# A change to a kernel

A Trainium2 kernel in raw Bass. Each change is traced through the code before it is run; then its result is given, and at the end why.

## The inputs

From the reference program:

~~~python
D_MODEL = 1024
BATCH = 1
SEQ = 2048
DEPTH = 1
DEC_BATCH = 1
DEC_SEQ = 32
PAST_LEN = 1024
CHUNK = 64
PLE_DIM = 256
EPS = 1e-6
N_BRANCH = 3
A_HEAD_DIM = 64
A_HEADS = D_MODEL // 128
A_KV_HEADS = 2
A_WIDTH = A_HEADS * A_HEAD_DIM
A_KV_WIDTH = A_KV_HEADS * A_HEAD_DIM
IDX_HEADS = 4
IDX_DIM = 64
IDX_W_SCALE = (IDX_HEADS * IDX_DIM) ** -0.5
TOPK_MAX = 256
Q_BLOCK = 128
B_WIDTH = D_MODEL // 2
B_GROUPS = 4
B_CHUNK = 128
C_WIDTH = D_MODEL // 2
C_CONV = 31
SPLIT_WIDTHS = (A_WIDTH, A_KV_WIDTH, A_KV_WIDTH, IDX_HEADS * IDX_DIM, IDX_DIM, IDX_HEADS, A_WIDTH,
                2 * B_WIDTH, B_WIDTH, 2 * C_WIDTH, C_WIDTH, N_BRANCH * D_MODEL)
IN_COLS = sum(SPLIT_WIDTHS)
kernel_name = "hybrid_dsa_gmlp_conformer_stream_step"
_drawn_inputs = setup_inputs
def setup_inputs(seed: int = 0) -> dict:
    key = jax.random.key(seed)
    ks = jax.random.split(key, 32)
    f32 = jnp.float32
    def nrm(k, shape, scale):
        return jax.random.normal(k, shape, f32) * scale
    return {
        'x_prompt': nrm(ks[0], (BATCH, SEQ, D_MODEL), 1.0),
        'x_sample': nrm(ks[1], (DEC_BATCH, DEC_SEQ, D_MODEL), 1.0),
        'cache_k': nrm(ks[2], (DEPTH, DEC_BATCH, PAST_LEN, A_KV_HEADS, A_HEAD_DIM), 1.0),
        'cache_v': nrm(ks[3], (DEPTH, DEC_BATCH, PAST_LEN, A_KV_HEADS, A_HEAD_DIM), 1.0),
        'cache_idx_k': nrm(ks[4], (DEPTH, DEC_BATCH, PAST_LEN, IDX_DIM), 1.0),
        'state_conv': nrm(ks[5], (DEPTH, DEC_BATCH, C_CONV - 1, C_WIDTH), 0.5),
        'p_prompt': nrm(ks[6], (DEPTH, BATCH, SEQ, PLE_DIM), 1.0),
        'p_sample': nrm(ks[7], (DEPTH, DEC_BATCH, DEC_SEQ, PLE_DIM), 1.0),
        'norm_g': 1.0 + nrm(ks[8], (DEPTH, D_MODEL), 0.05),
        'w_in': nrm(ks[9], (DEPTH, D_MODEL, IN_COLS), D_MODEL ** -0.5),
        'gmlp_ln_g': 1.0 + nrm(ks[10], (DEPTH, B_WIDTH), 0.05),
        'gmlp_ln_b': nrm(ks[11], (DEPTH, B_WIDTH), 0.02),
        'gmlp_ws': nrm(ks[12], (DEPTH, B_GROUPS, B_CHUNK, B_CHUNK), B_CHUNK ** -0.5),
        'gmlp_bs': 1.0 + nrm(ks[13], (DEPTH, B_GROUPS, B_CHUNK), 0.05),
        'conv_w': nrm(ks[14], (DEPTH, C_CONV, C_WIDTH), C_CONV ** -0.5),
        'conv_b': nrm(ks[15], (DEPTH, C_WIDTH), 0.02),
        'conv_ln_g': 1.0 + nrm(ks[16], (DEPTH, C_WIDTH), 0.05),
        'conv_ln_b': nrm(ks[17], (DEPTH, C_WIDTH), 0.02),
        'w_branch_a': nrm(ks[18], (DEPTH, A_WIDTH, D_MODEL), A_WIDTH ** -0.5),
        'w_branch_b': nrm(ks[19], (DEPTH, B_WIDTH, D_MODEL), B_WIDTH ** -0.5),
        'w_branch_c': nrm(ks[20], (DEPTH, C_WIDTH, D_MODEL), C_WIDTH ** -0.5),
        'w_out': nrm(ks[21], (DEPTH, D_MODEL, D_MODEL), D_MODEL ** -0.5),
        'ple_norm_g': 1.0 + nrm(ks[22], (DEPTH, D_MODEL), 0.05),
        'w_ple_gate': nrm(ks[23], (DEPTH, D_MODEL, D_MODEL), D_MODEL ** -0.5),
        'w_ple': nrm(ks[24], (DEPTH, PLE_DIM, D_MODEL), PLE_DIM ** -0.5),
        'final_norm_g': 1.0 + nrm(ks[25], (D_MODEL,), 0.05),
    }
def setup_inputs(seed=0):
    import zlib
    import numpy as np
    out = dict(_drawn_inputs(seed))
    spreads = {}
    factors = {'gmlp_ln_b': 2.758,
     'gmlp_bs': 6.35,
     'conv_b': 8.0,
     'conv_ln_g': 5.398,
     'conv_ln_b': 26.67,
     'ple_norm_g': 23.915,
     'cache_k': 3.47}
    for name, (base, spread) in spreads.items():
        noise = np.random.default_rng([zlib.crc32(name.encode()), seed]).standard_normal(out[name].shape)
        drawn = base * np.exp(spread * noise) if base else spread * noise
        out[name] = __import__('jax').numpy.asarray(drawn.astype(out[name].dtype))
    for name, factor in factors.items():
        out[name] = (out[name] * factor).astype(out[name].dtype)
    return out
~~~

## The kernel

This version passes the check below. Parts that the changes do not touch are left out, as marked.

~~~python
from contextlib import ExitStack
import numpy as np
import concourse.bass as bass
import concourse.mybir as mybir
from concourse.alu_op_type import AluOpType as ALU
F32 = mybir.dt.float32
F32R = mybir.dt.float32r
BF16 = mybir.dt.bfloat16
I32 = mybir.dt.int32
I16 = mybir.dt.int16
U16 = mybir.dt.uint16
U8 = mybir.dt.uint8
ACT = mybir.ActivationFunctionType
AX = mybir.AxisListType
P = 128
D = 1024
KD = D // P
SEQ, DEC, PAST = 2048, 32, 1024
TILES = SEQ // P + 1
DT = TILES - 1
# ... lines 21 to 23 left out
HD = 64
HEADS, KVH, IH = 8, 2, 4
# ... lines 26 to 44 left out
        self.eng, self.sem, self.base, self.n = eng, sem, 0, 0
# ... lines 46 to 54 left out
    vec = steps.eng
# ... lines 56 to 58 left out
    for _ in range(3):
# ... lines 60 to 79 left out
def f32(ap):
    return ap.bitcast(F32)
def at(t, n=P):
    return slice(t * n, min((t + 1) * n, TOK)) if isinstance(t, int) else bass.ds(t * n, n)
def real(t):
    return DEC if isinstance(t, int) and t == DT else P
# ... lines 86 to 135 left out
def attended_keys(t):
    return PAST + DEC if t == DT else P * (t + 1)
def queries_by_head(c):
    return c.T_dram[S_Q:S_Q + 4].rearrange("s q t -> (s q) t").rearrange("(h d) t -> d h t", d=HD)
def parts(keys):
    n = -(-keys // 512)
    w = -(-keys // (64 * n)) * 64
    return [(a, min(w, keys - a)) for a in range(0, keys, w)]
# ... lines 144 to 149 left out
    before = sum(len(scores_in(i, x)) for i in range(FIRST_SCORE[0], j + 1) for x in range(len(SPANS)) if (i, x) < (j, b))
# ... lines 151 to 188 left out
        self.fills, self.make, self.add = fills, make, add
def stage_select(c):
    nc, sb = c.nc, Sbuf(c.nc, c.after_convolve)
# ... lines 192 to 246 left out
        for t, _ in LOADED[:KEYS]:
# ... lines 248 to 372 left out
        do(vec.scalar_tensor_tensor(out=distance[:], in0=distance[:], scalar=-1.0, in1=distance[:], op0=ALU.mult, op1=ALU.max))
        without_search(0)
        without_search(1)
        for what, t, _ in PLAN:
# ... lines 377 to 396 left out
    nc, sb = c.nc, Sbuf(c.nc, c.after_convolve)
# ... lines 398 to 420 left out
    own_steps, parts = S("g_steps"), S("g_parts")
# ... lines 422 to 424 left out
    turned, copied, measured, normed, mixed, mix_read, multiplied, gated = (
        S("g_" + n) for n in ("turned", "copied", "measured", "normed", "mixed", "mix_read", "multiplied", "gated"))
    v_stored = c.normed_v_stored
    cols = lambda i: slice(PAIRS[i][0] * P, min((PAIRS[i][-1] + 1) * P, TOK))
# ... lines 429 to 620 left out
        for i, tiles in enumerate(PAIRS):
# ... lines 622 to 644 left out
    early, sb = Sbuf(nc, c.after_convolve), Sbuf(nc, c.after_project)
# ... lines 646 to 649 left out
    keys = c.scores_at + (6 * SEQ + 512) * 4
# ... lines 651 to 672 left out
    KEPT = CW_SPAN - 3 * P
# ... lines 674 to 694 left out
        dst, src = c.B_dram[2].rearrange("s q t -> q s t"), y[x % YS]
# ... lines 696 to 809 left out
        end = (j * len(SPANS) + b + 1) * KD - first_slice
# ... lines 811 to 844 left out
        dst = y[x % YS]
# ... lines 846 to 877 left out
        self.keys, self.first_queries, self.second_queries, self.rest_of_keys = keys, first_queries, second_queries, rest_of_keys
        self.split_first, self.split_second, self.values = split_first, split_second, values
def attend_loads(c):
    NV, HALF = PAST // P + 1, DT // 2
    row = lambda h, col: Sbuf(c.nc, c.scores_at + (h * SEQ + col) * 4)
    c.vraw = [row(1, 512)("a_vraw0", [P, HALF, P]), row(0, SEQ - HALF * P)("a_vraw1", [P, HALF, P])]
    c.vsraw = row(3, SEQ - NV * P)("a_vsraw", [P, NV, P])
    sb = row(6, 512)
    c.kraw = kraw = [sb(f"a_kraw{g}", [P, FIRST_KEYS]) for g in range(KVH)]
    c.kraw_rest = [row(4 + g, 512)(f"a_krest{g}", [P, SEQ - FIRST_KEYS]) for g in range(KVH)]
    sb = row(7, SEQ - NV * P)
    c.new_k = [sb(f"a_newk{g}", [P, DEC]) for g in range(KVH)]
    qs_second = c.qs_second = sb("a_qssecond", [P, HEADS, P], F32R)
    sb = Sbuf(c.nc, c.j_w_at)
    q_first = sb("a_qfirst", [P, HEADS, P])
    sb = Sbuf(c.nc, c.j_whi1_at + 2048)
    k_first = c.k_first = [[sb(f"a_kfirst{x}{g}", [P, P], F32R) for x in range(2)] for g in range(KVH)]
    c.nd_first = nd_first = Sbuf(c.nc, c.j_whi1_at)("a_ndfirst", [P, P])
    qs = c.qs_first = Sbuf(c.nc, c.j_wlo1_at)("a_qsfirst", [P, HEADS, P], F32R)
# ... lines 897 to 940 left out
def stage_convolve(c):
    nc, sb = c.nc, Sbuf(c.nc, c.after_project)
# ... lines 943 to 945 left out
    zeros, ones = sb("v_zeros", [P, LEFT]), sb("v_ones", [P, LEFT])
# ... lines 947 to 963 left out
    MADE, ADDED = CONV, CONV - 1
# ... lines 965 to 977 left out
        first = x * CW_SPAN - LEFT
# ... lines 979 to 983 left out
        for buf, slot, between in ((a, S_GA, stateT[:, s, :]), (g, S_GG, ones[:])):
# ... lines 985 to 991 left out
        for dst, src in pieces:
# ... lines 993 to 1003 left out
        for dst, src in pieces:
# ... lines 1005 to 1050 left out
        for row, name, n in ((0, "conv_w", CONV), (CONV, "conv_b", 1), (CONV + 1, "conv_ln_g", 1), (CONV + 2, "conv_ln_b", 1)):
# ... lines 1052 to 1072 left out
def stage_trunk(c):
    nc = c.nc
    sb = Sbuf(nc, c.after_hT)
# ... lines 1076 to 1088 left out
    NS, NAT = PAST + DEC, HD + IH
# ... lines 1090 to 1094 left out
    S, E = c.sem, c.early_sem
# ... lines 1096 to 1107 left out
    R = [ib(f"i_r{r}", [P, 512]) for r in range(4)]
# ... lines 1109 to 1115 left out
    g_full, squared, normed, turned, hi_done, lo_done = (E("n_" + n) for n in ("g_full", "squared", "normed", "turned", "hi", "lo"))
# ... lines 1117 to 1138 left out
        following = GROUPS[b + 1] if b + 1 < len(GROUPS) else range(0)
# ... lines 1140 to 1209 left out
        units = select.sync(sp, gmlp.load_v)
# ... lines 1211 to 1215 left out
        def low(j):
            pool.wait_ge(w_hi_done, j + 1)
            pool.tensor_tensor(w_lo[j % 2][:], w_raw[:], f32(w_hi[j % 2][:]), ALU.subtract).then_inc(w_lo_done, 1)
# ... lines 1219 to 1457 left out
        for _ in range(8):
# ... lines 1459 to 1488 left out
        def low(t):
            vec.wait_ge(hi_done, t + 1)
            vec.tensor_tensor(c.hT_lo[:, :, at(t)], pT[turn_bank(t)][:, :, 0:real(t)], f32(c.hT_hi[:, :, at(t)]), ALU.subtract
                              ).then_inc(lo_done, 1)
# ... lines 1493 to 1506 left out
        for b, tiles in enumerate(GROUPS[1:], 1):
# ... lines 1508 to 1517 left out
        for dst, src in ((slice(0, PAST), cacheT), (slice(PAST, NS), new_ik[:])):
# ... lines 1519 to 1525 left out
        for g, (tiles, bank) in enumerate(IW_GROUPS):
# ... lines 1527 to 1566 left out
HIGHEST = 3.0e38
class Actions:
    def __init__(self, start=None, turned=None, unit=None, scored=None, head=None, weigh=None, finish=None, end=None):
        nothing = lambda *_: None
        self.start, self.turned, self.unit, self.head = start or nothing, turned or nothing, unit or nothing, head or nothing
        self.weigh, self.finish, self.end = weigh or nothing, finish or nothing, end or nothing
        self.scored = scored or nothing
ORDER = [0, 3, 4, 1, 5, 2] + list(range(6, TILES))
def stage_attend(c):
    nc, sb = c.nc, Sbuf(c.nc, c.first)
    NS, NV, HALF = PAST + DEC, PAST // P + 1, DT // 2
    merge_buffers(c)
    QK, PT, PO = 3, (3, 4, 7), (5, 6)
    RING, KEPT = len(PT), 4
# ... lines 1581 to 1584 left out
    nd = [sb(f"a_nd{p}", [P, SEQ]) for p in range(2)]
# ... lines 1586 to 1588 left out
    L = [scores(f"a_l{h}", [P, SEQ]) for h in range(HEADS)]
    q2, qs, cache = [sb("a_q20", [P, HEADS, P])], [sb("a_qs0", [P, HEADS, P], F32R)], []
    pT_hi = [sb(f"a_pthi{v}", [P, 512], F32R) for v in range(KEPT)]
    pT_lo = [sb(f"a_ptlo{v}", [P, 512], F32R) for v in range(KEPT)]
    za = [sb(f"a_za{p}", [HD, HEADS, P]) for p in range(2)]
    oa = [sb(f"a_oa{p}", [HD, HEADS, P]) for p in range(2)]
    o_low = sb("a_olow", [HD, 512])
    factor = [sb(f"a_factor{g}", [HD, 512]) for g in range(KVH)]
# ... lines 1597 to 1602 stand in the diff
    second.at = c.j_wlo1_at - 4096
    qs.append(second("a_qs1", [P, HEADS, P], F32R))
    cache.append(second("a_cache1", [P, PAST // P, 2, HD]))
# ... lines 1606 to 1612 stand in the diff
    values_full, newk_full, vs_full, cache_full = S("a_values_full"), S("a_newk_full"), S("a_vs_full"), S("a_cache_full")
    cache_turned, cache_hi, cache_ready = S("a_cache_turned"), S("a_cache_hi"), S("a_cache_ready")
    hi_made, operands, late_steps, late_ready = S("a_hi_made"), S("a_operands"), S("a_late_steps"), S("a_late_ready")
    nd_full, q_full, za_full, q_hi, q_ready, o_done, stored = (
        [S(f"a_{n}{p}") for p in range(2)] for n in ("nd_full", "q_full", "za_full", "q_hi", "q_ready", "o_done", "stored"))
    qk_full = S("a_qk_full")
    qk_read = [S(f"a_qk_read{b}") for b in range(QK)]
    po_read, rs_stored, factor_full = ([S(f"a_{n}{g}") for g in range(KVH)] for n in ("po_read", "rs_stored", "factor_full"))
    mark = S("a_mark")
    rs_cleared, rs_made = S("a_rs_cleared"), S("a_rs_made")
    exp_done, rs_ready, pt_full, pt_hi, o_copied, factor_made = (
        S("a_" + n) for n in ("exp_done", "rs_ready", "pt_full", "pt_hi", "o_copied", "factor_made"))
    pt_free = [S(f"a_pt_free{u}") for u in range(RING)]
    pv_used = [S(f"a_pv_used{v}") for v in range(KEPT)]
    class Group:
        def __init__(self, n):
            self.n, self.i, self.g = n, n // KVH, n % KVH
# ... lines 1630 to 1635 stand in the diff
        return i // 2 - 1
    groups = [Group(n) for n in range(TILES * KVH)]
    CACHE_GROUPS, TRUNK_CLEARED_IN = range(20, 24), 12
    units = ring = keys = 0
# ... lines 1640 to 1651 stand in the diff
        group.cached = None
        if group.n in CACHE_GROUPS:
            u = ring % RING
            group.cached = (group.n - CACHE_GROUPS[0], u, in_slot[u], ring)
            in_slot[u], ring = in_slot[u] + 1, ring + 1
    last_prompt = groups[KVH * DT - 1]
# ... lines 1658 to 1664 stand in the diff
        window = [(older, x) for x in range(max(0, len(older.tiles) - FREE, kept(older) - 1), len(older.tiles))]
        window += [(previous, x) for x in range(kept(previous))]
        for n, unit in enumerate(group.units):
            beside, x = window[n * len(window) // len(group.units)]
            beside.due[x].append((group, unit))
# ... lines 1670 to 1675 stand in the diff
                e.unit(group, unit)
        for group in groups[:KVH]:
            for h in group.heads:
                e.head(group, h)
        for group in groups:
            following = groups[group.n + 1] if group.n + 1 < len(groups) else None
            e.start(group)
            for x in range(len(group.tiles)):
                e.turned(group, x)
                if x == min(1, len(group.tiles) - 1) and group.n:
                    e.finish(groups[group.n - 1])
                for scored, unit in group.due[x][0:1]:
                    e.unit(scored, unit)
                e.scored(group, x, following)
                for scored, unit in group.due[x][1:]:
                    e.unit(scored, unit)
                e.weigh(group, x, following)
                for scored, h in group.exponentials[x]:
# ... lines 1694 to 1699 stand in the diff
            t, p, n = ORDER[i], i % 2, splits_of_queries(i)
            if n:
                sp.wait_ge(q_ready[p], n)
            doubled(sp, q2[p][:, :, 0:real(t)], queries_by_head(c)[:, :, at(t)], q_full[p])
        def load_distances(i):
# ... lines 1705 to 1711 stand in the diff
                sp.wait_ge(factor_made, KVH * (i - 1))
            sp.dma_start(za[p][:, :, 0:real(t)], gates_of(t)).then_inc(za_full[p], 16)
        def share(group):
            g, i = group.g, group.i
            sp.wait_ge(rs_ready, group.n + 1)
# ... lines 1717 to 1723 stand in the diff
            sp.dma_start(factor[g][:], RS_dram[g].rearrange("h q -> (h q)").partition_broadcast(HD)).then_inc(factor_full[g], 16)
        def store(i):
            p = i % 2
            sp.wait_ge(o_done[p], (i // 2) * KVH + KVH)
            sp.dma_start(c.B_dram[0].rearrange("s q t -> (s q) t").rearrange("(h d) t -> d h t", d=HD)[:, :, at(ORDER[i])],
                         oa[p][:, :, 0:real(ORDER[i])]).then_inc(stored[p], 16)
# ... lines 1730 to 1738 left out
        for i in range(TILES):
            first, second = groups[KVH * i:KVH * i + KVH]
# ... lines 1741 to 1750 stand in the diff
                load_gates(i + 1)
# ... lines 1752 to 1754 left out
            if i == 0:
                for g in range(KVH):
                    doubled(sp, new_k[g][:], c.T_dram[S_K, g * HD:(g + 1) * HD, SEQ:SEQ + DEC], newk_full)
                sp.dma_start(vsraw[:, 0:NV - 1, :], c.I["cache_v"].rearrange("(t q g) d -> q t (g d)", q=P, g=KVH)).then_inc(vs_full, 16)
# ... lines 1759 to 1763 left out
            if i == DT - 2:
                sp.wait_ge(cache_turned, len(CACHE_GROUPS))
                sp.wait_ge(q_ready[1], splits_of_queries(DT - 1) + 1)
                sp.dma_start(c.m_o_raw[0][:], c.m_o_rows(0)).then_inc(c.m_o_full[0], 16)
            if i == DT - 1:
# ... lines 1769 to 1778 stand in the diff
        def split(i):
            p, n = i % 2, splits_of_queries(i)
# ... lines 1781 to 1801 stand in the diff
            pool.wait_ge(newk_full, 64)
            pool.wait_ge(vs_full, 32)
            zero = c.zero[0:rows]
            if len(src.shape) == 3:
                zero = zero.unsqueeze(2)
            pool.tensor_tensor(hi, src, zero.to_broadcast(list(src.shape)), ALU.add).then_inc(late_steps, 1)
# ... lines 1808 to 1825 stand in the diff
                c.wait_for_outputs(pool)
                c.wait_for_last_output(pool)
                c.wait_for_swish(pool)
                c.clear(pool, c.trunk_numbers)
# ... lines 1830 to 1833 left out
            if group.n:
                gate(groups[group.n - 1])
                end(groups[group.n - 1])
            if group is last_prompt:
# ... lines 1838 to 1846 stand in the diff
    for x in range(2):
        if x:
            splits += [(k_hi[g][:, FIRST_KEYS:], k_lo[g][:, FIRST_KEYS:], krest[g][:], (c.rest_full[g], 32)) for g in range(KVH)]
# ... lines 1850 to 1855 stand in the diff
    FIRST_KEYS_SPLIT, FIRST_VALUES_SPLIT, KEYS_SPLIT, VALUES_SPLIT = 1, 3, 5, 7
    late_splits = [(ks_hi[g][:, PAST:], ks_lo[g][:, PAST:], new_k[g][:], P) for g in range(KVH)]
    for g in range(KVH):
        for rows, tiles in ((P, slice(0, NV - 1)), (DEC, slice(NV - 1, NV))):
            dst = v_s[0:rows, tiles, g, :]
# ... lines 1861 to 1864 left out
    def cached_keys(x):
        g, half = divmod(x, 2)
        cols = slice(half * 512, half * 512 + 512)
        return g, range(4 * half, 4 * half + 4), ks_hi[g][:, cols], ks_lo[g][:, cols]
    def tensor(pe):
        def turn(group, x):
            kt, w, u, nu, nk, n, _ = group.tiles[x]
            if x == 0 and group.n == 0:
# ... lines 1873 to 1883 stand in the diff
            g, tiles, _, _ = cached_keys(x)
            pe.wait_ge(cache_full, 64)
            pe.wait_ge(pt_free[u], nu)
            for r, t in enumerate(tiles):
                last = pe.transpose(c.psum[:, PT[u], r * P:(r + 1) * P], cache[g][:, t].rearrange("q u d -> q (u d)"), c.ident[:])
            last.then_inc(pt_full, 1)
# ... lines 1890 to 1892 left out
        def unit(group, unit):
            h, s, a, w, b, nb, n = unit
            if group.i == 0:
                (hi, lo), q = c.k_first[group.g], c.qs_first
            else:
# ... lines 1898 to 1904 stand in the diff
                    c.wait_for_banks_read(pe, QK - 1)
                if group.i == 1:
                    c.wait_for_second_queries(pe)
                if group.i > 1:
                    pe.wait_ge(q_ready[group.p], splits_of_queries(group.i) + 1)
# ... lines 1910 to 1913 left out
                if group.t == DT:
                    pe.wait_ge(late_ready, len(late_splits))
# ... lines 1916 to 1923 stand in the diff
            v = v_s if group.t == DT else v_p
            pe.wait_ge(pt_free[u], nu + 1)
            if x + RING < tiles:
                turn(group, x + RING)
            if x == 0 and group.i:
                pe.wait_ge(po_read[g], group.i)
            if x == 0 and group.i == 0:
# ... lines 1931 to 1938 stand in the diff
                for y in range(min(2, len(following.tiles))):
                    if x == max(0, tiles - 2 + y):
                        turn(following, y)
        in_order(Actions(start=start, unit=unit, weigh=weigh))
    def scalar(act):
        def high(n):
            hi, _, src, (sem, count) = splits[n]
# ... lines 1946 to 1954 left out
        def head(group, h):
            n = group.keys
            for b, nb in {unit[4]: unit[5] for unit in group.units if unit[0] == h}.items():
                act.wait_ge(qk_read[b], nb + 1)
            lowest = len(parts(n)) - 1
            act.activation(L[h][:, 0:n], L[h][:, 0:n], ACT.Exp, bias=lows[:, h, lowest:lowest + 1], scale=-1.0,
                           accum_out=sums[:, h:h + 1]).then_inc(exp_done, 1)
        def turned(group, x):
            kt, w, u, nu, nk, n, number = group.tiles[x]
# ... lines 1964 to 1982 stand in the diff
            vec.wait_ge(hi_made, n + 1)
            vec.tensor_tensor(lo, src, f32(hi), ALU.subtract).then_inc(operands, 1)
# ... lines 1985 to 1989 left out
        def unit(group, unit):
# ... lines 1991 to 1994 left out
# ... lines 1995 to 2023 stand in the diff
            vec.transpose(rsT[group.g][:], rs[:]).then_inc(rs_ready, 1)
        def low(group, x):
            kt, w, u, nu, nk, n, number = group.tiles[x]
# ... lines 2027 to 2033 stand in the diff
                low(group, 0)
            if x == 1 and len(group.tiles) > 2:
                low(group, 2)
        def scored(group, x, following):
            ahead = x + 2 if x else 1
# ... lines 2039 to 2047 stand in the diff
                _, _, hi, lo = cached_keys(x)
                vec.tensor_tensor(lo, c.psum[:, PT[u], :], f32(hi), ALU.subtract).then_inc(pt_free[u], 1)
                vec.wait_ge(pt_free[u], nu + 1)
# ... lines 2051 to 2062 stand in the diff
        elif n in PT:
            eng.wait_ge(pt_free[PT.index(n)], in_slot[PT.index(n)])
        else:
            eng.wait_ge(po_read[PO.index(n)], TILES)
    c.wait_for_bank = wait_for_bank
    _, _, _, _, last_use, _, last_number = groups[-1].tiles[-1]
    c.weighed = lambda eng: eng.wait_ge(pv_used[last_number % KEPT], last_use + 1)
    c.attended = (stored[0], 16 * (DT // 2 + 1)), (stored[1], 16 * (DT // 2))
    return Programs(sync=sync, scalar=scalar, vector=vector, tensor=tensor, gpsimd=gpsimd)
MERGED = [(span, b) for span in range(len(SPANS)) for b in (1, 2, 0)]
def merge_buffers(c):
    nc, sb = c.nc, Sbuf(c.nc, c.first)
    c.m_weights = [(sb(f"m_whi{x}", [P, 4, D], F32R), sb(f"m_wlo{x}", [P, 4, D], F32R)) for x in range(3)]
# ... lines 2076 to 2081 left out
    rows = Sbuf(nc, c.scores_at)
    c.m_rows = [rows(f"m_row{r}", [P, D]) for r in range(KD)]
    c.m_after_rows = rows.at
# ... lines 2085 to 2090 stand in the diff
    c.m_o_rows = lambda s: c.B_dram[MERGED[s][1], :, :, MERGED[s][0] * SPAN:(MERGED[s][0] + 1) * SPAN].rearrange("s q t -> q s t")
def split_input(c, pool, s):
    u, zeros = s % 2, c.zero[:].unsqueeze(1).to_broadcast([P, 4, SPAN])
    pool.wait_ge(c.m_o_full[u], 16 * (s // 2 + 1))
    pool.tensor_tensor(c.m_o_hi[u][:], c.m_o_raw[u][:], zeros, ALU.add).then_inc(c.m_o_hi_done, 1)
    pool.wait_ge(c.m_o_hi_done, s + 1)
    pool.tensor_tensor(c.m_o_lo[u][:], c.m_o_raw[u][:], f32(c.m_o_hi[u][:]), ALU.subtract).then_inc(c.m_o_lo_done, 1)
def stage_merge(c):
    nc = c.nc
    sb = Sbuf(nc, c.m_after_weights)
# ... lines 2101 to 2109 left out
    sb = Sbuf(nc, c.m_after_rows)
# ... lines 2111 to 2114 left out
    S = c.sem
# ... lines 2116 to 2120 left out
    cols = lambda s: slice(MERGED[s][0] * SPAN, (MERGED[s][0] + 1) * SPAN)
# ... lines 2122 to 2151 left out
    def tensor(pe):
        for s in range(STEPS):
# ... lines 2154 to 2160 stand in the diff
            w_hi, w_lo = weights[x]
# ... lines 2162 to 2170 left out
                last.then_inc(product, 1)
# ... lines 2172 to 2178 stand in the diff
                act.copy(weights[x][0][:, k, :], rows[4 * (x - 1) + k][:]).then_inc(hi_done, 1)
# ... lines 2180 to 2187 left out
    def vector(vec):
        def low(x, k):
            vec.wait_ge(hi_done, 4 * (x - 1) + k + 1)
            vec.tensor_tensor(weights[x][1][:, k, :], rows[4 * (x - 1) + k][:], f32(weights[x][0][:, k, :]), ALU.subtract
                              ).then_inc(lo_done, 1)
# ... lines 2193 to 2196 left out
        for s, (span, b) in enumerate(MERGED):
            x = s % 3
            for n in range(8):
# ... lines 2200 to 2204 left out
                dst = merged[:, n, :] if x == 0 else tmp[n % 2][:, :]
# ... lines 2206 to 2219 left out
def stage_finish(c):
# ... lines 2221 to 2225 left out
    sb = Sbuf(nc, c.m_o1_at)
# ... lines 2227 to 2230 left out
    sb = Sbuf(nc, c.m_merged_at)
# ... lines 2232 to 2235 left out
    sb = Sbuf(nc, c.m_o0_at)
    wg_lo += [sb(f"f_wglo{k}", [P, D], F32R) for k in range(4, KD)]
    assert sb.at <= c.scores_at
    sb = Sbuf(nc, c.m_gates_at)
# ... lines 2240 to 2244 left out
    sb = Sbuf(nc, c.m_after_gates)
# ... lines 2246 to 2253 left out
    sb = Sbuf(nc, c.scores_at + 3 * D * 4)
# ... lines 2255 to 2259 left out
    S = c.sem
# ... lines 2261 to 2298 left out
    def low(vec, n):
        vec.wait_ge(w_hi_done, n + 1)
        vec.tensor_tensor(WEIGHTS[n][2], WEIGHTS[n][3][:], f32(WEIGHTS[n][1]), ALU.subtract).then_inc(w_lo_done, 1)
# ... lines 2302 to 2326 left out
        def three(bank, lhs_hi, lhs_lo, w_hi, w_lo, ks, row_ready=None, halves=range(2)):
# ... lines 2328 to 2390 left out
        zeros = c.zero[:].unsqueeze(1).to_broadcast([P, KD, P])
# ... lines 2392 to 2485 left out
        def end(t):
            p = t % 2
            vec.wait_ge(sig_done, t + 1)
            vec.wait_ge(ple_product, t + 1)
            do(vec.tensor_tensor(sig[:], pair(b_ple), sig[:], ALU.mult))
            vec.tensor_tensor(x[p][:], x[p][:], sig[:], ALU.add).then_inc(summed, 1)
            vec.wait_ge(last_squared, t + 1)
            root(1)
            if t == 0:
                vec.wait_ge(fing_full, 16)
            vec.scalar_tensor_tensor(out=y[p][:], in0=x[p][:], scalar=rstd[:], in1=fin_g[:], op0=ALU.mult,
                                     op1=ALU.mult).then_inc(finished[p], 1)
# ... lines 2498 to 2532 left out
        vec.scalar_tensor_tensor(out=y[p][:], in0=x[p][:], scalar=rstd[:], in1=fin_g[:], op0=ALU.mult, op1=ALU.mult).then_inc(finished[p], 1)
# ... lines 2534 to 2547 left out
def build(nc, I, O, stages=None):
    with ExitStack() as ctx:
# ... lines 2550 to 2553 left out
        def sem_of(passing, held, name):
            held.append(passing.enter_context(nc.semaphore(name)))
# ... lines 2556 to 2573 left out
        c.sem = lambda name: sem_of(c.passing, c.held, name)
# ... lines 2575 to 2578 left out
        c.psum = ctx.enter_context(nc.psum_tensor("psum", [P, 8, 512], F32))
        sb = Sbuf(nc, (nc.sbuf_base + 31) // 32 * 32)
        c.ident = sb("ident", [P, P])
        c.zero = sb("zero", [P, 1])
# ... lines 2583 to 2592 left out
        c.scale = sb("scale", [P, HEADS // 2])
        c.first = sb.at = (sb.at + 127) // 128 * 128
# ... lines 2595 to 2597 left out
        c.scores_at = nc.sbuf_usable_end // 256 * 256 - HEADS * SEQ * 4
        c.Y_dram = nc.dram_tensor("Y_dram", [4, P, CONVS], F32).ap()
        c.ND_dram = nc.dram_tensor("ND_dram", [TILES, P, SEQ], F32).ap()
        c.M_dram = nc.dram_tensor("M_dram", [KD, P, TOK], F32).ap()
        c.B_dram = nc.dram_tensor("B_dram", [3, 4, P, TOK], F32).ap()
        c.SC_dram = nc.dram_tensor("SC_dram", [TILES, P, SEQ], F32).ap()
        c.T_dram = nc.dram_tensor("T_dram", [SLOTS, P, TOK], F32).ap()
        identity_step = c.lasting_sem("identity_step")
        parts = [s(c) for s in (stages or STAGES)]
        block = ctx.enter_context(nc.Block())
# ... lines 2608 to 2639 left out
STAGES = [stage_constants, stage_trunk, stage_release_early, stage_attend, stage_release_trunk, stage_merge, stage_finish]
def kernel(**inputs):
# ... lines 2642 to 2649 left out
    for name, shape in OUTPUTS:
        O[name] = nc.dram_tensor(f"out_{name}", (int(np.prod(shape[:-1])), shape[-1]), F32,
# ... lines 2652 to 2655 left out
~~~

## The check

Each version is built for the chip and then run in the instruction-level simulator with its race detector on. The run must end, and the outputs must be finite and agree with the reference within bounds. A version can fail by a data race, a semaphore race, a deadlock, NaN or inf, wrong values, a read of memory that it has not written, or a refusal by the build. The simulator fills memory that was never written with NaN and refuses most reads of bytes that still belong to an earlier tile. The race detector takes semaphore waits and drains, with what follows from them, as order. Queue order serves between TensorE's matmuls and transposes, except in the row-tile case below; on another engine it does not order a compute instruction's write after an earlier compute instruction's read, whatever the distance. It also counts as data races, when nothing orders them, two engines on one PSUM bank and 32-partition quadrant, reads included; two matmuls from different row tiles of one tiling mode into one bank and quadrant; and two Pool instructions in which different Q7 cores both read or both write the same 16 partitions, the cores being counted from each operand's start partition. A wait on an engine's compute instruction covers its earlier compute instructions. Most reads of SBUF or PSUM bytes last written under another tensor's name are refused, padding included.

## Change 1, to the kernel above

~~~diff
--- before.py
+++ after.py
@@ -1597,6 +1597,7 @@
     lows = sb("a_lows", [P, HEADS, 4])
     sums = sb("a_sums", [P, HEADS])
     rs, rsT = sb("a_rs", [P, 32]), [sb(f"a_rsT{g}", [P, 32]) for g in range(KVH)]
+    slopes = sb("a_slopes", [P, KVH])
     assert sb.at <= c.m_o0_at
     second = Sbuf(nc, c.m_o0_at)
     cache.append(second("a_cache0", [P, PAST // P, 2, HD]))
@@ -1606,7 +1607,7 @@
     q2.append(second("a_q21", [P, HEADS, P]))
     assert second.at <= c.scores_at
     first_rows = [Sbuf(nc, where)(f"m_firstrows{x}", [P, 2, D]) for x, where in enumerate((
-        c.first + 2 * KVH * (SEQ + NS) * 4 + (DT + NV) * KVH * P * 4 + SEQ * 4, c.first + 2 * KVH * (SEQ + NS) * 4))]
+        c.first + 2 * KVH * (SEQ + NS) * 4 + (DT + NV) * KVH * P * 4 + SEQ * 4, c.scores_at + SEQ * 4))]
     RS_dram = nc.dram_tensor("RS_dram", [KVH, HEADS // KVH, P], F32).ap()
     S = c.sem
     own_steps = S("a_steps")
@@ -1630,6 +1631,13 @@
             self.t, self.m, self.p = ORDER[self.i], self.i // 2, self.i % 2
             self.keys = attended_keys(self.t)
             self.heads = range(4 * self.g, 4 * self.g + 4)
+            self.packed = self.t == DT
+            self.buffers = (2 + self.g,) if self.packed else self.heads
+            self.exponentials_before = HEADS * self.i + len(self.buffers) * self.g
+        def blocks(self, kt):
+            return range(kt, min(kt + 4, NV)) if self.packed else (kt,)
+        def columns(self, kt):
+            return P * len(self.blocks(kt)) if self.packed else 4 * P
     def uses(i):
         return i // 2 - (i % 2 == 0)
     def splits_of_queries(i):
@@ -1640,12 +1648,12 @@
     in_slot = [0] * RING
     for group in groups:
         group.units = []
-        for h in group.heads:
+        for h in group.buffers:
             for s, (a, w) in enumerate(parts(group.keys)):
                 group.units.append((h, s, a, w, units % QK, units // QK, units))
                 units += 1
         group.tiles = []
-        for kt in range(-(-group.keys // P)):
+        for kt in range(0, -(-group.keys // P), 4 if group.packed else 1):
             u = ring % RING
             group.tiles.append((kt, min(P, group.keys - kt * P), u, in_slot[u], keys // KEPT, ring, keys))
             in_slot[u], ring, keys = in_slot[u] + 1, ring + 1, keys + 1
@@ -1658,7 +1666,7 @@
     FREE, AHEAD = 3, 4
     for group in groups:
         group.due, group.exponentials = [[] for _ in group.tiles], [[] for _ in group.tiles]
-    for group in groups[KVH:]:
+    for group in groups[KVH:KVH * DT]:
         previous, older = groups[group.n - 1], groups[group.n - 2]
         kept = lambda group: len(group.tiles) - min(4, len(group.tiles) // 2)
         tiles = len(previous.tiles)
@@ -1670,6 +1678,10 @@
             if unit[1] == len(parts(group.keys)) - 1:
                 late = x + AHEAD if beside is previous else max(0, x + AHEAD - len(beside.tiles))
                 previous.exponentials[min(late, tiles - 1)].append((group, unit[0]))
+    for n, (group, unit) in enumerate((group, unit) for group in groups[KVH * DT:] for unit in group.units):
+        last_prompt.due[2 * n].append((group, unit))
+        if unit[1] == len(parts(group.keys)) - 1:
+            last_prompt.exponentials[2 * n + AHEAD].append((group, unit[0]))
     def in_order(e):
         for group in groups[:KVH]:
             for unit in group.units:
@@ -1694,6 +1706,13 @@
                     e.head(scored, h)
             e.end(group)
         e.finish(groups[-1])
+    def of_group(buf, group):
+        view = buf[group.p][:, 4 * group.g:4 * group.g + 4, :]
+        return view[:, :, 0:DEC] if group.packed else view.rearrange("d h t -> d (h t)")
+    def factor_of(group):
+        return factor[group.g][:].rearrange("d (h t) -> d h t", h=4)[:, :, 0:DEC] if group.packed else factor[group.g][:]
+    def by_head(group, view):
+        return view[:, 0:4 * DEC].rearrange("d (h t) -> d h t", h=4) if group.packed else view
     gates_of = lambda t: c.T_dram[S_ZA:S_ZA + 4].rearrange("s q t -> (s q) t").rearrange("(h d) t -> d h t", d=HD)[:, :, at(t)]
     def sync(sp):
         def load_queries(i):
@@ -1705,7 +1724,11 @@
             t, p, n = ORDER[i], i % 2, uses(i)
             if n:
                 sp.wait_ge(exp_done, HEADS * (i - 1))
-            sp.dma_start(nd[p][:, 0:attended_keys(t)], c.ND_dram[t, :, 0:attended_keys(t)]).then_inc(nd_full[p], 16)
+            if t == DT:
+                for r in range(4):
+                    sp.dma_start(nd[p][r * DEC:(r + 1) * DEC, 0:attended_keys(t)], c.ND_dram[t, 0:DEC, 0:attended_keys(t)]).then_inc(nd_full[p], 16)
+            else:
+                sp.dma_start(nd[p][:, 0:attended_keys(t)], c.ND_dram[t, :, 0:attended_keys(t)]).then_inc(nd_full[p], 16)
         def load_gates(i):
             t, p = ORDER[i], i % 2
             if i >= 2:
@@ -1717,7 +1740,10 @@
             if i:
                 sp.wait_ge(factor_full[g], 16 * i)
             for x in range(P // 32):
-                sp.dma_start(RS_dram[g, :, x * 32:(x + 1) * 32], rsT[g][x * 32 + 4 * g:x * 32 + 4 * g + 4, :]).then_inc(rs_stored[g], 16)
+                if group.packed:
+                    sp.dma_start(RS_dram[g, x:x + 1, 0:DEC], rsT[g][x * 32 + 4 * g:x * 32 + 4 * g + 1, :]).then_inc(rs_stored[g], 16)
+                else:
+                    sp.dma_start(RS_dram[g, :, x * 32:(x + 1) * 32], rsT[g][x * 32 + 4 * g:x * 32 + 4 * g + 4, :]).then_inc(rs_stored[g], 16)
             sp.wait_ge(rs_stored[g], 64 * (i + 1))
             if i:
                 sp.wait_ge(o_done[(i - 1) % 2], KVH * ((i - 1) // 2) + g + 1)
@@ -1741,10 +1767,6 @@
             share(first)
             if 0 < i < TILES - 2:
                 load_queries(i + 2)
-            if i == DT:
-                _, _, _, _, nk, _, number = last_prompt.tiles[-1]
-                sp.wait_ge(pv_used[number % KEPT], nk + 1)
-                sp.dma_start(first_rows[1][:], first_weight[:, 2:4]).then_inc(c.m_first_full[1], 16)
             if i:
                 store(i - 1)
             if i + 1 < TILES:
@@ -1769,10 +1791,16 @@
                 first_weight = c.I["w_branch_" + "abc"[MERGED[0][1]]].rearrange("(k q) n -> q k n", q=P)
                 sp.wait_ge(qk_read[last_prompt.units[-1][4]], last_prompt.units[-1][5] + 1)
                 sp.dma_start(first_rows[0][:], first_weight[:, 0:2]).then_inc(c.m_first_full[0], 16)
-        sp.wait_ge(pt_full, groups[KVH * DT].tiles[-1][5] + 1)
-        for x in (1, 2):
-            for k in range(4):
-                sp.dma_start(c.m_rows[4 * (x - 1) + k][:], c.m_weight(x, k)).then_inc(c.m_row_full[x], 16)
+                sp.wait_ge(pt_full, groups[KVH * DT - 2].tiles[-1][5] + 1)
+                sp.dma_start(first_rows[1][:], first_weight[:, 2:4]).then_inc(c.m_first_full[1], 16)
+                for k in range(2):
+                    sp.dma_start(c.m_rows[k][:], c.m_weight(1, k)).then_inc(c.m_row_full[1], 16)
+        sp.wait_ge(c.m_second_lo, 2)
+        for k in range(2, 4):
+            sp.dma_start(c.m_rows[k][:], c.m_weight(1, k)).then_inc(c.m_row_full[1], 16)
+        sp.wait_ge(pt_full, groups[-1].tiles[-1][5] + 1)
+        for k in range(4):
+            sp.dma_start(c.m_rows[4 + k][:], c.m_weight(2, k)).then_inc(c.m_row_full[2], 16)
         c.store_last = lambda: store(TILES - 1)
     def gpsimd(pool):
         zeros = c.zero[:].unsqueeze(1).to_broadcast([P, HEADS, P])
@@ -1781,21 +1809,21 @@
             pool.wait_ge(q_full[p], n * 32 + 32)
             if n:
                 pool.wait_ge(exp_done, HEADS * (i - 1))
-            pool.tensor_tensor(qs[p][:], q2[p][:], zeros, ALU.add).then_inc(q_hi[p], 1)
+            q = slice(0, real(ORDER[i]))
+            pool.tensor_tensor(qs[p][:, :, q], q2[p][:, :, q], zeros[:, :, q], ALU.add).then_inc(q_hi[p], 1)
             pool.wait_ge(q_hi[p], n + 1)
-            pool.tensor_tensor(qs[p][HD:P], q2[p][HD:P], f32(qs[p][HD:P]), ALU.subtract).then_inc(q_ready[p], 1)
+            pool.tensor_tensor(qs[p][HD:P, :, q], q2[p][HD:P, :, q], f32(qs[p][HD:P, :, q]), ALU.subtract).then_inc(q_ready[p], 1)
             pool.wait_ge(q_ready[p], n + 1)
-        def of_group(buf, group):
-            return buf[group.p][:, 4 * group.g:4 * group.g + 4, :].rearrange("d h t -> d (h t)")
         def gate(group):
             pool.wait_ge(factor_full[group.g], 16 * (group.i + 1))
             pool.wait_ge(za_full[group.p], group.m * 16 + 16)
-            pool.tensor_tensor(factor[group.g][:], factor[group.g][:], of_group(za, group), ALU.mult).then_inc(factor_made, 1)
+            f = factor_of(group)
+            pool.tensor_tensor(f, f, of_group(za, group), ALU.mult).then_inc(factor_made, 1)
             pool.wait_ge(factor_made, group.n + 1)
         def end(group):
             o = of_group(oa, group)
             pool.wait_ge(po_read[group.g], group.i + 1)
-            pool.tensor_tensor(o, o, factor[group.g][:], ALU.mult).then_inc(o_done[group.p], 1)
+            pool.tensor_tensor(o, o, factor_of(group), ALU.mult).then_inc(o_done[group.p], 1)
             pool.wait_ge(o_done[group.p], group.m * KVH + group.g + 1)
         def late_split(n):
             hi, lo, src, rows = late_splits[n]
@@ -1808,18 +1836,21 @@
             pool.wait_ge(late_steps, n + 1)
             pool.tensor_tensor(lo, src, f32(hi), ALU.subtract).then_inc(late_ready, 1)
             pool.wait_ge(late_ready, n + 1)
-        def merge_weights(ks):
+        def merge_weights():
             hi, lo = c.m_weights[0]
             zero = c.zero[:].to_broadcast([P, D])
-            for k in ks:
-                row = first_rows[k // 2][:, k % 2, :]
-                pool.wait_ge(c.m_first_full[k // 2], 16)
+            for k in range(2):
+                row = first_rows[0][:, k, :]
+                pool.wait_ge(c.m_first_full[0], 16)
                 pool.tensor_tensor(hi[:, k, :], row, zero, ALU.add).then_inc(c.m_first_hi, 1)
                 pool.wait_ge(c.m_first_hi, k + 1)
                 pool.tensor_tensor(lo[:, k, :], row, f32(hi[:, k, :]), ALU.subtract).then_inc(c.m_first_lo, 1)
                 pool.wait_ge(c.m_first_lo, k + 1)
         c.wait_for_products(pool)
         pool.memset(rs[:], 0.0).then_inc(rs_cleared, 1)
+        for g in range(KVH):
+            for r in range(4):
+                pool.memset(slopes[r * DEC:(r + 1) * DEC, g:g + 1], 2.0 ** -(4 * g + r + 1)).then_inc(rs_cleared, 1)
         split(2)
         for group in groups:
             if group.n == TRUNK_CLEARED_IN:
@@ -1838,9 +1869,7 @@
                 pool.wait_ge(qk_full, last_prompt.units[-1][6] + 1)
                 split_input(c, pool, 0)
                 pool.wait_ge(c.m_o_lo_done, 1)
-                merge_weights(range(2))
-            if group.n == KVH * DT:
-                merge_weights(range(2, 4))
+                merge_weights()
         gate(groups[-1])
         end(groups[-1])
     splits = [(k_hi[g][:, 0:FIRST_KEYS], k_lo[g][:, 0:FIRST_KEYS], kraw[g][:], (c.k_full, 64)) for g in range(KVH)]
@@ -1850,6 +1879,7 @@
         for g in range(KVH):
             dst = v_p[:, x * HALF:(x + 1) * HALF, g, :]
             splits.append((dst[:, :, 0:HD], dst[:, :, HD:P], vraw[x][:, :, g * HD:(g + 1) * HD], ((c.v_full, values_full)[x], 16)))
+    SECOND_ROWS_AT = (7, 9)
     SPLITS_AT = {0: (2, 3), 2: (4,), 3: (5,), 5: (6,), 6: (7,)}
     WIDE = next(group for group in groups if len(group.tiles) > HALF)
     assert WIDE.n > 7
@@ -1873,11 +1903,11 @@
                 c.wait_for_banks_read(pe, len(SPANS) - 1)
                 c.wait_for_tails_copied(pe)
             if x == 0:
-                pe.wait_ge(exp_done, HEADS * group.i + 4 * group.g + 4)
+                pe.wait_ge(exp_done, group.exponentials_before + len(group.buffers))
             if nu:
                 pe.wait_ge(pt_free[u], nu)
-            for r, h in enumerate(group.heads):
-                last = pe.transpose(c.psum[0:w, PT[u], r * P:(r + 1) * P], L[h][:, kt * P:kt * P + w], c.ident[:])
+            for r, (h, block) in enumerate((h, block) for h in group.buffers for block in group.blocks(kt)):
+                last = pe.transpose(c.psum[0:w, PT[u], r * P:(r + 1) * P], L[h][:, block * P:block * P + w], c.ident[:])
             last.then_inc(pt_full, 1)
         def turn_cache(group):
             x, u, nu, n = group.cached
@@ -1898,7 +1928,7 @@
                 (hi, lo), q = (ks_hi[group.g], ks_lo[group.g]) if group.t == DT else (k_hi[group.g], k_lo[group.g]), qs[group.p]
             if group.i == 1:
                 q = c.qs_second
-            if s == 0 and h == 4 * group.g:
+            if s == 0 and h == group.buffers[0]:
                 if group.n == 0:
                     c.wait_for_first_queries(pe)
                     c.wait_for_early_cleared(pe)
@@ -1916,8 +1946,9 @@
                     pe.wait_ge(cache_ready, len(CACHE_GROUPS))
             if nb:
                 pe.wait_ge(qk_read[b], nb)
-            pe.matmul(c.psum[:, b, 0:w], q[:, h, :], hi[:, a:a + w], start=True, stop=False)
-            pe.matmul(c.psum[:, b, 0:w], q[:, h, :], lo[:, a:a + w], start=False, stop=True).then_inc(qk_full, 1)
+            queries = q[:, 4 * group.g:4 * group.g + 4, 0:DEC] if group.packed else q[:, h, :]
+            pe.matmul(c.psum[:, b, 0:w], queries, hi[:, a:a + w], start=True, stop=False)
+            pe.matmul(c.psum[:, b, 0:w], queries, lo[:, a:a + w], start=False, stop=True).then_inc(qk_full, 1)
         def weigh(group, x, following):
             kt, w, u, nu, nk, n, number = group.tiles[x]
             g, tiles, kept = group.g, len(group.tiles), number % KEPT
@@ -1931,8 +1962,13 @@
                 pe.wait_ge(operands, FIRST_VALUES_SPLIT + g)
             if x == 0 and group is WIDE:
                 pe.wait_ge(operands, VALUES_SPLIT + 1)
-            pe.matmul(c.psum[:, PO[g], :], v[0:w, kt, g, :], pT_hi[kept][0:w, :], start=(x == 0), stop=False)
-            pe.matmul(c.psum[:, PO[g], :], v[0:w, kt, g, :], pT_lo[kept][0:w, :], start=False, stop=(x == tiles - 1)).then_inc(pv_used[kept], 1)
+            blocks = group.blocks(kt)
+            for r, block in enumerate(blocks):
+                cols, n = (slice(r * P, (r + 1) * P), P) if group.packed else (slice(0, 4 * P), 4 * P)
+                pe.matmul(c.psum[:, PO[g], 0:n], v[0:w, block, g, :], pT_hi[kept][0:w, cols], start=(x == 0 and r == 0), stop=False)
+                last = pe.matmul(c.psum[:, PO[g], 0:n], v[0:w, block, g, :], pT_lo[kept][0:w, cols], start=False,
+                                 stop=(x == tiles - 1 and r == len(blocks) - 1))
+            last.then_inc(pv_used[kept], 1)
             if x + RING == tiles and group.cached:
                 turn_cache(group)
             if following:
@@ -1964,19 +2000,26 @@
             act.wait_ge(pt_full, n + 1)
             if nk:
                 act.wait_ge(pv_used[number % KEPT], nk)
-            act.activation(pT_hi[number % KEPT][0:w, :], c.psum[0:w, PT[u], :], ACT.Copy).then_inc(pt_hi, 1)
-        def end(group):
-            if group.cached:
+            n = group.columns(kt)
+            act.activation(pT_hi[number % KEPT][0:w, 0:n], c.psum[0:w, PT[u], 0:n], ACT.Copy).then_inc(pt_hi, 1)
+        def scored(group, x, following):
+            if group.cached and x == len(group.tiles) - 1:
                 x, u, nu, n = group.cached
                 act.wait_ge(pt_full, n + 1)
                 act.copy(cached_keys(x)[2], c.psum[:, PT[u], :]).then_inc(cache_hi, 1)
+        def weigh(group, x, following):
+            if group is last_prompt and x in SECOND_ROWS_AT:
+                k = SECOND_ROWS_AT.index(x)
+                act.wait_ge(c.m_first_full[1], 16)
+                act.wait_ge(qk_read[last_prompt.units[-1][4]], last_prompt.units[-1][5] + 1)
+                act.copy(c.m_weights[0][0][:, 2 + k, :], first_rows[1][:, k, :]).then_inc(c.m_second_hi, 1)
         def finish(group):
             kt, w, u, nu, nk, n, number = group.tiles[-1]
             act.wait_ge(pv_used[number % KEPT], nk + 1)
             if group.n:
                 act.wait_ge(po_read[1 - group.g], group.i + group.g)
-            act.activation(o_low[:], c.psum[HD:P, PO[group.g], :], ACT.Copy).then_inc(o_copied, 1)
-        in_order(Actions(start=start, head=head, turned=turned, finish=finish, end=end))
+            act.activation(by_head(group, o_low[:]), by_head(group, c.psum[HD:P, PO[group.g], :]), ACT.Copy).then_inc(o_copied, 1)
+        in_order(Actions(start=start, scored=scored, head=head, turned=turned, weigh=weigh, finish=finish))
     def vector(vec):
         def split(n):
             hi, lo, src, _ = splits[n]
@@ -1995,29 +2038,30 @@
             if unit is groups[KVH].units[0]:
                 c.wait_for_last_output(vec)
             n_d = c.nd_first if group.i == 0 else nd[group.p]
-            if s == 0 and h == 0:
+            if s == 0 and h == group.buffers[0] and group.g == 0:
                 if group.i:
-                    vec.wait_ge(nd_full[group.p], uses(group.i) * 16 + 16)
+                    vec.wait_ge(nd_full[group.p], uses(group.i) * 16 + (64 if group.packed else 16))
                 else:
                     vec.wait_ge(c.nd_first_full, 16)
             if s == 1 and h == 0 and group is GUARDED:
                 vec.wait_ge(late_ready, len(late_splits))
             if s:
-                _, _, _, _, previous, uses_of_bank, _ = group.units[(h - 4 * group.g) * len(parts(group.keys)) + s - 1]
+                _, _, _, _, previous, uses_of_bank, _ = group.units[(h - group.buffers[0]) * len(parts(group.keys)) + s - 1]
                 vec.wait_ge(qk_read[previous], uses_of_bank + 1)
             vec.wait_ge(qk_full, n + 1)
             vec.sem_inc(mark, 1)
             vec.tensor_tensor_reduce(out=L[h][:, a:a + w], in0=c.psum[:, b, 0:w], in1=n_d[:, a:a + w],
-                                     scale=2.0 ** -(h + 1), scalar=lows[:, h, s - 1:s] if s else HIGHEST, op0=ALU.add, op1=ALU.min,
+                                     scale=slopes[:, group.g:group.g + 1] if group.packed else 2.0 ** -(h + 1), scalar=lows[:, h, s - 1:s] if s else HIGHEST, op0=ALU.add, op1=ALU.min,
                                      accum_out=lows[:, h, s:s + 1]).then_inc(qk_read[b], 1)
         def start(group):
             for n in SPLITS_AT.get(group.n, ()):
                 split(n)
-            vec.wait_ge(exp_done, HEADS * group.i + 4 * group.g + 4)
-            vec.wait_ge(rs_cleared, 1)
+            vec.wait_ge(exp_done, group.exponentials_before + len(group.buffers))
+            vec.wait_ge(rs_cleared, 1 + 4 * KVH)
             if group.n:
                 vec.wait_ge(rs_ready, group.n)
-            vec.reciprocal(rs[:, 4 * group.g:4 * group.g + 4], sums[:, 4 * group.g:4 * group.g + 4]).then_inc(rs_made, 1)
+            h, n = group.buffers[0], len(group.buffers)
+            vec.reciprocal(rs[:, 4 * group.g:4 * group.g + n], sums[:, h:h + n]).then_inc(rs_made, 1)
             vec.wait_ge(rs_made, group.n + 1)
             if group.i:
                 vec.wait_ge(rs_stored[group.g], 64 * group.i)
@@ -2027,7 +2071,8 @@
             vec.wait_ge(pt_hi, number + 1)
             if nk:
                 vec.wait_ge(pv_used[number % KEPT], nk)
-            vec.tensor_tensor(pT_lo[number % KEPT][0:w, :], c.psum[0:w, PT[u], :], f32(pT_hi[number % KEPT][0:w, :]), ALU.subtract
+            n = group.columns(kt)
+            vec.tensor_tensor(pT_lo[number % KEPT][0:w, 0:n], c.psum[0:w, PT[u], 0:n], f32(pT_hi[number % KEPT][0:w, 0:n]), ALU.subtract
                               ).then_inc(pt_free[u], 1)
         def turned(group, x):
             if x == 0 and group.n == 0:
@@ -2039,9 +2084,16 @@
             if ahead < len(group.tiles):
                 low(group, ahead)
         def weigh(group, x, following):
-            if x == len(group.tiles) - 1 and following:
-                low(following, 0)
-        def end(group):
+            if group is last_prompt and x - 1 in SECOND_ROWS_AT:
+                k = SECOND_ROWS_AT.index(x - 1)
+                vec.wait_ge(c.m_second_hi, k + 1)
+                vec.tensor_tensor(c.m_weights[0][1][:, 2 + k, :], first_rows[1][:, k, :], f32(c.m_weights[0][0][:, 2 + k, :]), ALU.subtract
+                                  ).then_inc(c.m_second_lo, 1)
+            if x == len(group.tiles) - 1:
+                low_of_cache(group)
+                if following:
+                    low(following, 0)
+        def low_of_cache(group):
             if group.cached:
                 x, u, nu, n = group.cached
                 vec.wait_ge(cache_hi, x + 1)
@@ -2051,12 +2103,12 @@
                 vec.sem_inc(cache_ready, 1)
                 vec.sem_inc(cache_turned, 1)
         def finish(group):
-            o = oa[group.p][:, 4 * group.g:4 * group.g + 4, :].rearrange("d h t -> d (h t)")
             vec.wait_ge(o_copied, group.n + 1)
             if group.m:
                 vec.wait_ge(stored[group.p], group.m * 16)
-            vec.tensor_tensor(o, c.psum[0:HD, PO[group.g], :], o_low[:], ALU.add).then_inc(po_read[group.g], 1)
-        in_order(Actions(start=start, turned=turned, unit=unit, scored=scored, weigh=weigh, finish=finish, end=end))
+            vec.tensor_tensor(of_group(oa, group), by_head(group, c.psum[0:HD, PO[group.g], :]), by_head(group, o_low[:]), ALU.add
+                              ).then_inc(po_read[group.g], 1)
+        in_order(Actions(start=start, turned=turned, unit=unit, scored=scored, weigh=weigh, finish=finish))
     def wait_for_bank(eng, n):
         if n < QK:
             eng.wait_ge(qk_read[n], len(range(n, units, QK)))
@@ -2085,6 +2137,7 @@
     c.m_first_full = [c.sem(f"m_first_full{x}") for x in range(2)]
     c.m_row_full = [None] + [c.sem(f"m_row_full{x}") for x in (1, 2)]
     c.m_first_hi, c.m_first_lo = c.sem("m_first_hi"), c.sem("m_first_lo")
+    c.m_second_hi, c.m_second_lo = c.sem("m_second_hi"), c.sem("m_second_lo")
     c.m_o_full = [c.sem(f"m_o_full{u}") for u in range(2)]
     c.m_o_hi_done, c.m_o_lo_done = c.sem("m_o_hi_done"), c.sem("m_o_lo_done")
     c.m_weight = lambda x, k: c.I["w_branch_" + "abc"[MERGED[x][1]]][k * P:(k + 1) * P, :]
@@ -2154,7 +2207,8 @@
             x, u = s % 3, s % 2
             if s == 0:
                 c.wait_for_trunk_cleared(pe)
-                pe.wait_ge(c.m_first_lo, 4)
+                pe.wait_ge(c.m_first_lo, 2)
+                pe.wait_ge(c.m_second_lo, 2)
             elif s < 3:
                 pe.wait_ge(lo_done, 4 * s)
             pe.wait_ge(c.m_o_lo_done, s + 1)
@@ -2172,7 +2226,7 @@
     def scalar(act):
         c.wait_for_trunk_cleared(act)
         c.weighed(act)
-        act.wait_ge(c.m_first_lo, 4)
+        act.wait_ge(c.m_first_lo, 2)
         for x in (1, 2):
             act.wait_ge(c.m_row_full[x], 64)
             for k in range(4):
~~~

### Trace

**Step 1. Hunks in order.**
- `slopes`, [P, 2], is added before `assert sb.at <= c.m_o0_at`.
- `first_rows[1]` moves to `c.scores_at + SEQ * 4`, the bytes of L[1].
- `Group` gains `packed`, `buffers`, `blocks`, `columns` and `exponentials_before`. Tile DT packs four heads by 32 queries into one buffer, L[2] or L[3].
- The schedule puts the packed units into `last_prompt.due`.
- Sync: four `nd` loads, a packed `share`, earlier weight rows, and a split of the `m_rows` loads.
- Pool: a narrower `split`, views in `gate` and `end`, `merge_weights` for two rows, and eight memsets of `slopes` on `rs_cleared`.
- TensorE: packed transposes, queries and weighting.
- ScalarE and VectorE: narrower copies, the cache copy moved, second-row splitting on `m_second_hi` and `m_second_lo`.
- Merge: the waits on `m_first_lo` drop to 2.

**Step 2. Units and exponentials.** `parts(1056)` gives n=3, w=384: spans 384, 384, 288. Groups 32 and 33 each have three units, at x = 0, 2, 4 and 6, 8, 10 of group 31, which has 16 tiles. Their exponentials land at x=8 and x=14, inside the list. `exponentials_before` is 128 and 129, so the waits are 129 and 130; sixteen tiles of 8 plus two is 130. Counts agree.

**Step 3. Is L[2] rewritten while group 30 still needs it?** VectorE writes L[2] after `vec.wait_ge(qk_full, n + 1)`. That matmul is issued in group 31, after group 30's last transposes, and the Trainium skill's TensorE page says matmuls complete in program order. `sums[:, 2:3]` is rewritten by `head` after `qk_read`, which covers the earlier reciprocal on VectorE. Both are ordered.

**Step 4. Distances and slopes by partition.** Queries `q[:, 4g:4g+4, 0:DEC]` give output partition r*32+q. The four `nd` loads place rows 0:32 at r*32, and slopes hold 2^-(4g+r+1) there, equal to the old `2.0 ** -(h + 1)`. `uses(16)` is 7, so the wait is 112+64=176. Earlier loads of nd[0] reach 112 and the four add 64. It needs the full total, so no partial count passes. The scale operand becomes a [P,1] fp32 operand beside another fp32 one, which agrees with the rule of one dtype for two pointer scalars. The builder's treatment of it is not printed.

**Step 5. Transposes and weighting.** Packed tiles are kt=0, 4, 8. The first two have four blocks of 128 keys, the last one block with w=32. Columns are 512, 512, 128. The PO group is `[:, 0:128]`, with `start` only at x=0, r=0. Readers use only 0:128 through `by_head`. `low` runs for tile 1 at `scored` x=0 and tile 2 at `turned` x=1, so three tiles are covered. No gap appears.

**Step 6. Reciprocals.** `rs[:, 4g:4g+1]` comes from sums column 2+g. After the 32x32 transposes, partition x*32+4g holds head x's 32 queries, and `RS_dram[g, x:x+1, 0:DEC]` takes that row. The other 96 columns hold an earlier tile's values, already written, and `factor_of` skips them.

**Step 7. Reused score bytes.** `first_rows[1]` and rows 0, 1 are loaded after `pt_full` reaches group 30's last transpose, so L[0] and L[1] are free; packed buffers are 2 and 3. Rows 2 and 3 reuse `first_rows[1]` after `m_second_lo` 2, which follows both VectorE reads. Rows 4 to 7 await the final transpose. `m_row_full[1]` totals 64. ScalarE at x=7 awaits a load whose condition is group 30's transposes, so no cycle shows in printed lines. The weight destination was k_hi and k_lo; ScalarE first awaits the last prompt unit's `qk_read`.

**Step 8. Cache copy.** TensorE turns the cache at x+3==tiles, ScalarE copies at the last `scored`, and VectorE subtracts at the last `weigh`, before `low(following, 0)`. The order follows ring order and closes through `cache_hi`.

**Step 9. Pool neighbours of the added memsets.** The stream is:
`pool.memset(rs[:], 0.0).then_inc(rs_cleared, 1)`
`pool.memset(slopes[r * DEC:(r + 1) * DEC, g:g + 1], ...).then_inc(rs_cleared, 1)`, for g=0,1 and r=0..3, then `split(2)`.
The rs memset starts at partition 0 over 128 partitions: core 2 writes 32..47, core 3 writes 48..63. For r=1 the output starts at partition 32, so, counted from that start as the check states, core 0 writes 32..47 and core 1 writes 48..63. Different cores write the same 16 partitions. Is there a wait between? None is printed, neither after the rs memset nor inside the loop; `rs_cleared` is awaited only by VectorE. The GPSIMD page warns that consecutive Pool instructions are no barrier between cores, and each core goes on once its own share is done. At r=2 and r=3 the same holds for 64..95 and 96..127.

**Step 10. Does the other side close it?** `split(2)` begins with `pool.wait_ge(q_full[p], n * 32 + 32)`, a load's semaphore, which does not follow from the slope memsets. Its full-width write to `qs` again uses core 2 on 32..47, against core 0 of the r=1 memset. Within the loop, each r always uses cores 0 and 1 on its own partitions, so the memsets do not conflict among themselves. The bytes of `rs`, `slopes` and `qs` are distinct; the check's wording speaks of the same 16 partitions, reads included, not the same bytes. Elsewhere the shifted `qs[p][HD:P, :, q]` is fenced by `q_hi` and `q_ready` waits.

**Step 11. VectorE's use of slopes.** `vec.wait_ge(rs_cleared, 1 + 4 * KVH)` is 9, the total of 1+8, met in `start` of group 0, long before the first packed unit. No semaphore ambiguity.

**Step 12. Weighing.** Arithmetic, counts and memory reuse of the packed path close. The added memsets at partitions 32, 64 and 96 follow a full-width Pool memset, and precede a full-width Pool write, with no Pool completion wait. This comes early in the stage, on every schedule. The remaining doubt is whether distinct bytes excuse it. The forecast is a data race reported between Pool instructions.

Verdict before the run: it fails with a data race (chance of passing: 36 in 100).

### Result

The version was refused by the build.

~~~text
AssertionError: matmul: the stationary operand (lhsT) lowers to [[1024, 128], [128, 4], [1, 32]], which must be a [K, M] pattern with exactly one free dimension (got 3 dims including the partition dim); slice or rearrange lhsT so its free dims merge (the compiler back end: "RHS AP can only have one free dimension")
  line 2691, in _: s.tensor(pe)
  line 1978, in tensor: in_order(Actions(start=start, unit=unit, weigh=weigh))
  line 1700, in in_order: e.unit(scored, unit)
  line 1950, in unit: pe.matmul(c.psum[:, b, 0:w], queries, hi[:, a:a + w], start=True, stop=False)
~~~

## Trying a fix

The message refuses lhsT `[[1024, 128], [128, 4], [1, 32]]`: 128 partitions, then four heads at step 128 with 32 queries each. `q[:, 4 * group.g:4 * group.g + 4, 0:DEC]` makes it, since `qs` keeps a pitch of P per head and only DEC are taken, so the free dims cannot merge. Change 1's `queries` line set it off; no trace step found this. The operand needs one free dimension of 4*32 = 128 columns per group. The Pool `split` already rewrites `qs`, so it can store tile DT's eight heads at pitch 32 in `qs[p][:, 0:KVH, :]`; group g then is `q[:, group.g, :]`. Repacking there needs no buffer and no extra instruction, and splitting the matmul would lose the packing. Other printed matmul operands have one free dim. Step 9's unfenced `slopes` memsets are fenced too.

~~~diff
--- before.py
+++ after.py
@@ -1811,7 +1811,10 @@
                 pool.wait_ge(exp_done, HEADS * (i - 1))
             q = slice(0, real(ORDER[i]))
-            pool.tensor_tensor(qs[p][:, :, q], q2[p][:, :, q], zeros[:, :, q], ALU.add).then_inc(q_hi[p], 1)
+            dst = qs[p][:, :, q]
+            if ORDER[i] == DT:
+                dst = qs[p][:, 0:KVH, :].rearrange("q g t -> q (g t)").rearrange("q (h t) -> q h t", h=HEADS)
+            pool.tensor_tensor(dst, q2[p][:, :, q], zeros[:, :, q], ALU.add).then_inc(q_hi[p], 1)
             pool.wait_ge(q_hi[p], n + 1)
-            pool.tensor_tensor(qs[p][HD:P, :, q], q2[p][HD:P, :, q], f32(qs[p][HD:P, :, q]), ALU.subtract).then_inc(q_ready[p], 1)
+            pool.tensor_tensor(dst[HD:P, :, :], q2[p][HD:P, :, q], f32(dst[HD:P, :, :]), ALU.subtract).then_inc(q_ready[p], 1)
             pool.wait_ge(q_ready[p], n + 1)
         def gate(group):
@@ -1849,7 +1852,9 @@
         c.wait_for_products(pool)
         pool.memset(rs[:], 0.0).then_inc(rs_cleared, 1)
+        pool.wait_ge(rs_cleared, 1)
         for g in range(KVH):
             for r in range(4):
                 pool.memset(slopes[r * DEC:(r + 1) * DEC, g:g + 1], 2.0 ** -(4 * g + r + 1)).then_inc(rs_cleared, 1)
+        pool.wait_ge(rs_cleared, 1 + 4 * KVH)
         split(2)
         for group in groups:
@@ -1947,5 +1952,5 @@
             if nb:
                 pe.wait_ge(qk_read[b], nb)
-            queries = q[:, 4 * group.g:4 * group.g + 4, 0:DEC] if group.packed else q[:, h, :]
+            queries = q[:, group.g, :] if group.packed else q[:, h, :]
             pe.matmul(c.psum[:, b, 0:w], queries, hi[:, a:a + w], start=True, stop=False)
             pe.matmul(c.psum[:, b, 0:w], queries, lo[:, a:a + w], start=False, stop=True).then_inc(qk_full, 1)
~~~

Each packed stationary operand is now 128 contiguous columns, and column r*32+q still holds head 4g+r, query q, so `nd` and `slopes` match. The rewrite of `qs[0]` stays behind `exp_done` 120 and `q_ready`. The new waits reach 1 and 9 from Pool's own earlier memsets, so they cannot deadlock. The main risk is what the refusal hid: the builder may reject a tensor as `scale` in `tensor_tensor_reduce`, or a race may show in the reused rows. Chance of passing: 66 in 100.

The patched version passed the check.

The build now accepts the packed operand and the check passes, though the patched version was not run on a chip. The patch cures the fault and keeps the packing. The heads could also be packed earlier, in the load of `q2`.

## Why change 1 failed

The deciding rule is that outside the DoubleRow modes a stationary operand, as lowered, has exactly one free dimension. It comes from the message, which quotes the compiler back end. Two free dims, both of count above 1, merge only where the outer step equals the inner count times the inner step. Before the change `q[:, h, :]` took one whole head row at a time, which satisfied the rule whatever the pitch between heads.

On a chip. The build refuses this version, so no program exists and nothing reaches a chip.

The trace in hindsight. Step 4 went wrong. It quoted `q[:, 4g:4g+4, 0:DEC]`, mapped it to output partitions r*32+q and went on to slopes, assuming without checking that the matmul accepts the view as lhsT. Step 5 holds for the transposes and the weighting that it covers; no later step returned to the query operand. The printed shape `sb("a_qs0", [P, HEADS, P], F32R)` was enough to see the mismatch.

Step 12 also ranked a simulator race first, although a refused operand stops the build before any simulation.

The hazard of steps 9 and 10, the `slopes` memsets beginning at partitions 32, 64 and 96 beside full-width Pool writes, was never run unfenced. The patched version puts a Pool wait on `rs_cleared` on each side of those memsets, so its pass neither confirms nor refutes the race.

To carry over. When a change packs several heads into one matmul by slicing the stationary operand, write out its [step, count] pairs and check that the free dims merge into one; a slice narrower than the head step does not.
